# A change to a kernel

A Trainium2 kernel in Tile. Each change is traced through the code before it is run; then its result is given, and at the end why.

## The inputs

From the reference program:

~~~python
D_MODEL = 1024
BATCH = 1
SEQ = 2048
DEPTH = 1
D_MIX = D_MODEL
D_MLSTM = D_MIX // 2
D_POOL = D_MIX - D_MLSTM
N_MLSTM_HEADS = 4
HEAD_DIM = D_MLSTM // N_MLSTM_HEADS
POOL_WINDOWS = (2, 4, 8, 16)
N_POOL_GROUPS = len(POOL_WINDOWS)
POOL_GROUP_DIM = D_POOL // N_POOL_GROUPS
N_DIRS = 2
N_GATE_COLS = N_DIRS * 2 * N_MLSTM_HEADS
D_IN_PROJ = 4 * D_MLSTM + N_GATE_COLS + D_POOL
D_FF = 4 * D_MODEL
CHUNK = 128
EPS = 1e-6
kernel_name = "hybrid_mlstm_pool_adaln_encoder"
_drawn_inputs = setup_inputs
def setup_inputs(seed: int = 0) -> dict:
    key = jax.random.key(seed)
    ks = jax.random.split(key, 17)
    f32 = jnp.float32
    H = N_MLSTM_HEADS
    def nrm(k, shape, scale):
        return jax.random.normal(k, shape, f32) * scale
    x = nrm(ks[0], (BATCH, SEQ, D_MODEL), 1.0)
    c = nrm(ks[1], (BATCH, D_MODEL), 1.0)
    w_ada = nrm(ks[2], (DEPTH, D_MODEL, 6 * D_MODEL), D_MODEL ** -0.5)
    b_ada = nrm(ks[3], (DEPTH, 6 * D_MODEL), 0.02)
    g_mix = 1.0 + nrm(ks[4], (DEPTH, D_MODEL), 0.05)
    w_in = nrm(ks[5], (DEPTH, D_MODEL, D_IN_PROJ), D_MODEL ** -0.5)
    b_igate = nrm(ks[6], (DEPTH, N_DIRS, H), 0.1)
    b_fgate = (jnp.broadcast_to(jnp.linspace(3.0, 6.0, H, dtype=f32), (DEPTH, N_DIRS, H))
               + nrm(ks[7], (DEPTH, N_DIRS, H), 0.1))
    g_head = 1.0 + nrm(ks[8], (DEPTH, D_MLSTM), 0.05)
    w_pool = nrm(ks[9], (DEPTH, N_POOL_GROUPS, POOL_GROUP_DIM, POOL_GROUP_DIM), POOL_GROUP_DIM ** -0.5)
    pool_scale = 1.0 + nrm(ks[10], (DEPTH, D_POOL), 0.1)
    w_out = nrm(ks[11], (DEPTH, D_MIX, D_MODEL), D_MIX ** -0.5)
    g_ffn = 1.0 + nrm(ks[12], (DEPTH, D_MODEL), 0.05)
    w_ff1 = nrm(ks[13], (DEPTH, D_MODEL, D_FF), D_MODEL ** -0.5)
    w_ff2 = nrm(ks[14], (DEPTH, D_FF, D_MODEL), D_FF ** -0.5)
    g_final = 1.0 + nrm(ks[15], (D_MODEL,), 0.05)
    return {"x": x, "c": c, "w_ada": w_ada, "b_ada": b_ada, "g_mix": g_mix, "w_in": w_in,
            "b_igate": b_igate, "b_fgate": b_fgate, "g_head": g_head, "w_pool": w_pool,
            "pool_scale": pool_scale, "w_out": w_out, "g_ffn": g_ffn, "w_ff1": w_ff1,
            "w_ff2": w_ff2, "g_final": g_final}
def setup_inputs(seed=0):
    import zlib
    import numpy as np
    out = dict(_drawn_inputs(seed))
    spreads = {}
    factors = {'b_igate': 8.0, 'g_head': 5.602}
    for name, (base, spread) in spreads.items():
        noise = np.random.default_rng([zlib.crc32(name.encode()), seed]).standard_normal(out[name].shape)
        drawn = base * np.exp(spread * noise) if base else spread * noise
        out[name] = __import__('jax').numpy.asarray(drawn.astype(out[name].dtype))
    for name, factor in factors.items():
        out[name] = (out[name] * factor).astype(out[name].dtype)
    return out
~~~

## The kernel

This version passes the check below. Parts that the changes do not touch are left out, as marked.

~~~python
from contextlib import ExitStack
import concourse.bass as bass
import concourse.tile as tile
from concourse import mybir
from concourse.masks import make_identity
from concourse._compat import with_exitstack
F32 = mybir.dt.float32
F32R = mybir.dt.float32r
BF16 = mybir.dt.bfloat16
AF = mybir.ActivationFunctionType
ALU = mybir.AluOpType
PSUM = bass.MemoryType.PSUM
DRAM = bass.MemoryType.DRAM
P = 128
D = 1024
T = 2048
KT = D // P
NT = T // P
NB = T // 512
H = 4
# ... lines 21 to 27 left out
VG = 272
@with_exitstack
def block_kernel(ctx, tc, x, x_t, cb, w_ada, b_ada, g_mix, g_ffn, g_head, p_scale, w_col, w_vg,
                 w_v2, w_o, w_1, w_2, w_pool, b_gate, edge, g_fin, out):
    nc = tc.nc
    ve, sc, gp, pe, dma = nc.vector, nc.scalar, nc.gpsimd, nc.tensor, nc.sync.dma_start
    def asf(ap):
        return ap.bitcast(F32)
    dram = ctx.enter_context(tc.tile_pool(name="dram", bufs=1, space=DRAM))
    const = ctx.enter_context(tc.tile_pool(name="const", bufs=1))
    big = ctx.enter_context(tc.tile_pool(name="big", bufs=7))
    mix = ExitStack()
    wev = mix.enter_context(tc.tile_pool(name="wev", bufs=3))
    big8 = mix.enter_context(tc.tile_pool(name="big8", bufs=1))
    wq = mix.enter_context(tc.tile_pool(name="wq", bufs=2))
    wp = mix.enter_context(tc.tile_pool(name="wp", bufs=2))
    psA = mix.enter_context(tc.tile_pool(name="psA", bufs=2, space=PSUM))
    def raw(name, n=D):
        t = wp.tile([P, D], F32, tag="raw", name=name, bufs=3)
# ... lines 47 to 59 left out
    def small(name, src, n):
        t = const.tile([P, n], F32, name=name)
        dma(t, src)
        return t
    c_bc = wp.tile([P, D], F32, tag="bc", name="c_bc", bufs=1)
# ... lines 65 to 67 left out
    s1 = const.tile([P, KT], F32, name="s1")
    s2 = const.tile([P, KT], F32, name="s2")
    G2 = const.tile([P, 2, P], F32, name="G2")
    rstd2 = const.tile([P, NT], F32, name="rstd2")
    def late_consts():
        return (small("gffn", g_ffn, KT), small("ghead", g_head, H), small("pscale", p_scale, 4),
                small("bgate", b_gate, 2))
    dma_act = nc.scalar.dma_start
    qk_d = [[dram.tile([P, 2, 512], F32, name=f"qkd{h}_{b}") for b in range(NB)] for h in range(H)]
# ... lines 77 to 90 stand in the diff
    def mod_sum(j, w):
        ve.scalar_tensor_tensor(w, w, 1.0, c_bc, ALU.mult, ALU.mult, accum_out=mod[:, j:j + 1])
    def mod_col(j):
        w = raw(f"ada{j}")
        dma(w, w_ada[j])
        mod_sum(j, w)
        ve.tensor_tensor(mod[:, j:j + 1], mod[:, j:j + 1], bada[:, j:j + 1], ALU.add)
    def rstd_of(dst, ss, n):
        m = dst.shape[1]
        gp.tensor_scalar(dst, ss, 1.0 / n, EPS, ALU.mult, ALU.add)
        gp.tensor_tensor(dst, dst, mhalf[:, :m], ALU.pow)
    Hh, Hl = [None] * NB, [None] * NB
    with tc.tile_pool(name="pv", bufs=1) as pv, tc.tile_pool(name="psV", bufs=2, space=PSUM) as psV:
        ts = []
        for i in range(4):
            t = pv.tile([P, D], F32, tag="xt", name=f"xt{i}", bufs=4)
# ... lines 107 to 109 left out
        gmix = small("gmix", g_mix, KT)
        ada = []
        for k in range(0, KT, 2):
            w = big.tile([P, 4, D], F32, tag="big", name=f"ada_{k}")
# ... lines 114 to 116 left out
            if k == 0:
                vraw = big.tile([P, 4 * D], F32, tag="big", name="vraw")
                vgr = vraw[:, :KT * VG].rearrange("p (a n) -> p a n", a=KT)
                dma(vgr, w_vg)
            if k == 2:
                v2r = [vraw[:, KT * VG:KT * VG + D], raw("v2r")]
# ... lines 123 to 127 left out
        for n in range(2):
            q = slice(512 * n, 512 * n + 512)
            ps = tp(f"c{n}")
            pe.matmul(ps, ones[0:1, :], c_row[:, q], start=True, stop=True)
            sc.activation(sgc[:, q], ps, AF.Sigmoid)
            ve.tensor_tensor(c_bc[:, q], ps, sgc[:, q], ALU.mult)
        bsc = pv.tile([P, KT], F32, name="bsc")
        ve.tensor_scalar(bsc, bada[:, 8:16], 1.0, None, ALU.add)
        def stats(i, t):
            ss = rstd2[:, i:i + 1]
            junk = evt(f"jk{i}").bitcast(BF16)
            ins = sc.activation(junk[:, :D], t, AF.Square, accum_out=ss)
            if i == 0:
                tc.keep_in_program_order(ins)
            rstd_of(ss, ss, D)
# ... lines 143 to 149 stand in the diff
                i = 4 * b + j
                t = raw(f"xs{i}")
                dma(t, x[i * P:(i + 1) * P, :])
                ve.tensor_scalar(dg[:, j], ident, stats(i, t), None, ALU.mult)
            h_tiles(b)
            xk = []
            for q in range(4):
                t = pv.tile([P, 2, 512], F32, tag="xt", name=f"xk{b}_{q}", bufs=4)
# ... lines 158 to 165 left out
        def split_k(b, k, src):
            hf = pv.tile([P, 512], F32, tag="hf", name=f"hf{b}_{k}", bufs=2)
            sc.activation(hf, src, AF.Identity, bias=mod[:, k:k + 1], scale=s1[:, k:k + 1])
            sc.copy(Hh[b][:, k, :], hf)
            ve.tensor_tensor(Hl[b][:, k, :], hf, asf(Hh[b][:, k, :]), ALU.subtract)
# ... lines 171 to 176 left out
        def norm_later(b, rb, xk, k):
            ve.tensor_tensor(xk[k], xk[k], rb, ALU.mult)
            split_k(b, k, xk[k])
        vgh, vgl, v2h, v2l = [], [], [], []
        def vg_weights(p2):
            hh = pv.tile([P, 2, VG], F32R, name=f"vgh{p2}")
            hl = pv.tile([P, 2, VG], F32R, name=f"vgl{p2}")
            r = vgr[:, 2 * p2:2 * p2 + 2]
            tc.keep_in_program_order(sc.copy(hh, r))
            ve.tensor_tensor(hl, r, asf(hh), ALU.subtract)
            vgh.extend((hh[:, 0], hh[:, 1]))
            vgl.extend((hl[:, 0], hl[:, 1]))
        def v2_weights(p4):
            hh = wq.tile([P, 4, 256], F32R, tag="whi", name=f"v2h{p4}")
            hl = wq.tile([P, 4, 256], F32R, tag="wlo", name=f"v2l{p4}")
            tc.keep_in_program_order(sc.copy(hh, v2r[p4]))
            ve.tensor_tensor(hl, v2r[p4], asf(hh), ALU.subtract)
            v2h.extend(hh[:, a] for a in range(4))
            v2l.extend(hl[:, a] for a in range(4))
        vacc = {}
        def vg_mm(i, k):
# ... lines 198 to 206 left out
            hh, hl = Hh[b][:, k, j * P:(j + 1) * P], Hl[b][:, k, j * P:(j + 1) * P]
            st, en = k == 0, k == KT - 1
            pe.matmul(pa[:, :VG], hh, vgh[k], start=st, stop=False)
            pe.matmul(pb[:, :256], hh, v2h[k], start=st, stop=False)
            pe.matmul(pa[:, :VG], hh, vgl[k], start=False, stop=False)
            pe.matmul(pb[:, :256], hh, v2l[k], start=False, stop=False)
# ... lines 213 to 257 left out
    def gate_rows(pg):
# ... lines 259 to 261 left out
        ps = tp("gT")
# ... lines 263 to 267 left out
        sc.activation(t0, t0, AF.Exp, scale=-1.0)
        sc.activation(t0, t0, AF.Ln, bias=1.0)
# ... lines 270 to 281 left out
        ps = tp("gL")
        pe.transpose(ps[0:1, 0:P], lasts[:, 0:1], ident)
        pe.transpose(ps[0:1, P:2 * P], lasts[:, 1:2], ident)
        rows = pg.tile([1, 4, P], F32, name="g_rows")
# ... lines 286 to 298 left out
        ps = tp("gM")
# ... lines 300 to 313 left out
        sc.activation(a, u, AF.Exp, bias=mp)
# ... lines 315 to 317 left out
        sc.activation(wk, v, AF.Exp, bias=ul)
        sc.activation(m_, m_, AF.Exp, scale=-1.0)
# ... lines 320 to 322 left out
        ps = tp("gC")
# ... lines 324 to 332 left out
        ps = tp("gD")
        pe.matmul(ps[:, 0:P], ones, dd, start=True, stop=True)
        ve.tensor_copy(decb, ps[:, 0:P])
    def col_weights(ci):
        r = raw(f"wr{ci}").rearrange("p (k n) -> p k n", k=KT)
        dma(r, w_col[ci])
        hh = wq.tile([P, KT, P], F32R, tag="whi", name=f"wh{ci}")
        hl = wq.tile([P, KT, P], F32R, tag="wlo", name=f"wl{ci}")
        sc.copy(hh, r)
        ve.tensor_tensor(hl, r, asf(hh), ALU.subtract)
        return hh, hl
    def col_mm(ci, b, w):
        hh, hl = w
        ps = mm(f"c{ci}_{b}")
        for k in range(KT):
            pe.matmul(ps, hh[:, k], Hh[b][:, k], start=k == 0, stop=False)
            pe.matmul(ps, hh[:, k], Hl[b][:, k], start=False, stop=False)
            pe.matmul(ps, hl[:, k], Hh[b][:, k], start=False, stop=k == KT - 1)
            if k in (2, 5, 7):
                yield
        return ps
    def mod_row(j0):
        return mod_d[j0:j0 + KT, :].rearrange("(o a) n -> o (a n)", o=1).broadcast_to([P, D])
    with tc.tile_pool(name="pu", bufs=2) as pu, tc.tile_pool(name="psU", bufs=2, space=PSUM) as psU:
        wpl = pu.tile([P, 4, P], F32, name="wpl", bufs=1)
        dma(wpl, w_pool)
        edgec = pu.tile([P, 64], F32, name="edgec", bufs=1)
        dma(edgec, edge)
        pgs = ExitStack()
        pg = pgs.enter_context(tc.tile_pool(name="pg", bufs=1))
        gates = gate_rows(pg)
        w = col_weights(15)
        for g in (3, 2, 1, 0):
            win = WIN[g]
            hw = win // 2
            u = pu.tile([P, T + 16], F32, tag="u", name=f"u{g}")
            gp.memset(u[:, 0:8], 0.0)
            gp.memset(u[:, T + 8:T + 16], 0.0)
            for b in range(NB):
# ... lines 372 to 380 left out
                sc.copy(u[:, 8 + 512 * b:8 + 512 * b + 512], ps)
# ... lines 382 to 384 left out
            s = pu.tile([P, T + 16], F32, tag="s", name=f"s{g}", bufs=1)
            n = T + 15
            ve.tensor_tensor(s[:, 0:n], u[:, 0:n], u[:, 1:n + 1], ALU.add)
            d = 2
            while d < win:
                n -= d
                ve.tensor_tensor(s[:, 0:n], s[:, 0:n], s[:, d:n + d], ALU.add)
                d *= 2
            s = s[:, 8 - hw:8 - hw + T]
            ve.tensor_tensor(s[:, 0:8], s[:, 0:8], edgec[:, 16 * g:16 * g + 8], ALU.mult)
# ... lines 395 to 401 stand in the diff
            for n in range(2):
                ps = psU.tile([P, 512], F32, tag="y", name=f"wof{g}_{n}")
                pe.matmul(ps, wpl[:, g], wr[:, 512 * n:512 * n + 512], start=True, stop=True)
                e = evt(f"woe{g}_{n}")[:, :512]
                sc.copy(e, ps)
                dma(wo_d[g][:, 512 * n:512 * n + 512], e)
            for j in MODS[g]:
                mod_col(j)
        pgs.close()
        for k in range(KT):
            ve.scalar_tensor_tensor(s2[:, k:k + 1], mod[:, 32 + k:33 + k], 1.0, gffn[:, k:k + 1],
                                    ALU.add, ALU.mult)
    with tc.tile_pool(name="ps_", bufs=2) as sp, tc.tile_pool(name="psS", bufs=1, space=PSUM) as psS:
        def qk_proj(h, C):
            def k_post(b, ps):
                vt = sp.tile([P, 4, 129], F32, tag="va", name=f"va{h}_{b}", bufs=2)
                dma(vt, v_d[b][h])
                e = evt(f"k{h}_{b}")[:, :512]
                sc.copy(e, ps)
                dma(qk_d[h][b][:, 1, :], e)
                yield
# ... lines 423 to 428 left out
                kb = sp.tile([P, 4, P], F32, tag="kb", name=f"kb{h}_{b}", bufs=1)
                r1 = r0 + 64
                ve.tensor_tensor(kb, pt, wkcol[:, r1:r1 + 4].unsqueeze(2).broadcast_to([P, 4, P]), ALU.mult)
                ve.tensor_tensor(kf, pt, wkcol[:, r0:r0 + 4].unsqueeze(2).broadcast_to([P, 4, P]), ALU.mult)
                dma(kw_d[h][b], kf)
                yield
                for j0 in (3, 1):
                    kv = psS.tile([P, 2, 256], F32, tag="kv", name=f"kvb{h}_{4 * b + j0}")
                    for j in (j0, j0 - 1):
# ... lines 438 to 442 left out
                        Cn = sp.tile([P, 129], F32, tag="Cb", name=f"Cb{h}_{c}", bufs=17)
                        if c == NT - 1:
                            ve.tensor_copy(Cn, kvj)
                        else:
                            ve.scalar_tensor_tensor(Cn, C[c], decb[:, r1 + j:r1 + j + 1], kvj,
                                                    ALU.mult, ALU.add)
                        C[c - 1] = Cn
                    yield
            def q_post(b, ps):
                e = evt(f"q{h}_{b}")[:, :512]
                sc.mul(e, ps, float(P) ** -0.5)
# ... lines 454 to 459 left out
            for n in range(2 * NB):
                is_k = (n < NB) == (h == 0)
                b = NB - 1 - n % NB if is_k else n % NB
# ... lines 463 to 480 left out
        def scan(h, Cb):
            X = {}
            def s0(c):
# ... lines 484 to 499 left out
                X[c].update(W=ua[:, 0], A=ua[:, 1])
            def s1(c):
                x_ = X[c]
                W, A = x_["W"], x_["A"]
# ... lines 504 to 508 left out
                sc.activation(W[:, 0], W[:, 0], AF.Exp, bias=vcol[:, r0:r0 + 1])
                sc.activation(W[:, 1], W[:, 1], AF.Exp, bias=vcol[:, 64 + r0:65 + r0])
                S = psS.tile([P, 512], F32, tag="S", name=f"S{h}_{c}")
                pe.matmul(S[:, 0:P], x_["k"], x_["q"], start=True, stop=True)
                ve.tensor_tensor(W, W, S[:, 0:P].unsqueeze(1).broadcast_to([P, 2, P]), ALU.mult)
                ve.tensor_tensor(A, A, x_["q"].unsqueeze(1).broadcast_to([P, 2, P]), ALU.mult)
            def s2(c):
                x_ = X[c]
                W, A, v = x_["W"], x_["A"], x_["v"]
                a = c % 2
                r0 = h * NT + c
                num = psS.tile([P, 2, 256], F32, tag="num", name=f"n{h}_{c}", bufs=2)
                Cf = X.get("C")
                pe.matmul(num[:, 0, 0:129], W[:, 0], v, start=True, stop=c == 0)
                if c > 0:
                    pe.matmul(num[:, 0, 0:129], A[:, 0], Cf, start=False, stop=True)
                pe.matmul(num[:, 1, 0:129], W[:, 1], v, start=True, stop=c == NT - 1)
                if c < NT - 1:
                    pe.matmul(num[:, 1, 0:129], A[:, 1], Cb[c], start=False, stop=True)
                    kv = psS.tile([P, 2, 256], F32, tag="kv", name=f"kvf{h}_{c}")[:, 0, 0:129]
                    pe.matmul(kv, x_["w"], v, start=True, stop=True)
# ... lines 530 to 532 left out
                    else:
                        ve.scalar_tensor_tensor(Cn, Cf, decb[:, r0:r0 + 1], kv, ALU.mult, ALU.add)
# ... lines 535 to 538 left out
                ve.scalar_tensor_tensor(den.unsqueeze(2), num[:, :, P:P + 1], -1.0, den.unsqueeze(2),
                                        ALU.mult, ALU.max)
                ve.reciprocal(den, den)
                if a == 0:
                    X["hm"] = sp.tile([P, 2, P], F32, tag="hm", name=f"hm{h}_{c}", bufs=2)
                    X["ss"] = sp.tile([P, 2], F32, tag="ss", name=f"hss{h}_{c}")
                hm, ss = X["hm"], X["ss"]
                ve.tensor_scalar(hm[:, a], num[:, 0, 0:P], den[:, 0:1], None, ALU.mult)
                ve.scalar_tensor_tensor(hm[:, a], num[:, 1, 0:P], den[:, 1:2], hm[:, a], ALU.mult, ALU.add)
                jk = sp.tile([P, P], BF16, tag="jk", name=f"jk{h}_{c}", bufs=1)
                sc.activation(jk, hm[:, a], AF.Square, accum_out=ss[:, a:a + 1])
                if a == 1:
                    rstd_of(ss, ss, P)
                    ve.tensor_tensor(hm, hm, ss.unsqueeze(2).broadcast_to([P, 2, P]), ALU.mult)
                    X[c]["hm"] = hm
            def s3(c):
                b, j = divmod(c, 4)
                hm = X[c]["hm"]
                pt = tp(f"hT{h}_{c}")
                pe.transpose(pt[:, 0:P], hm[:, 0], ident)
                pe.transpose(pt[:, P:2 * P], hm[:, 1], ident)
                if j == 1:
                    X["e"] = sp.tile([P, 512], F32, tag="hme", name=f"hme{h}_{b}", bufs=1)
# ... lines 562 to 568 stand in the diff
            s1(0)
            for c in range(NT + 2):
                if c + 2 < NT:
                    s0(c + 2)
                if c + 1 < NT:
                    s1(c + 1)
                yield
                if c < NT:
                    s2(c)
                yield
                if 2 <= c and c % 2 == 1:
                    s3(c - 2)
                yield
        def o_proj(h):
            w = col_weights(8 + h)
            for b in range(NB):
                ps = yield from col_mm(8 + h, b, w)
                e = evt(f"o{h}_{b}")[:, :512]
                sc.copy(e, ps)
                dma_act(o_d[b][:, h, :], e)
        def out_sums(gt1):
            for k in range(4):
                rows = [raw(f"os{h}_{k}") for h in range(2)]
                for h, src in enumerate((w_o[k], wo_d[k])):
                    dma(rows[h], src)
                yield
                for h in range(2):
                    ve.tensor_tensor(rows[h], rows[h], gt1, ALU.mult)
                    yield
                b11, b12, b21, b22 = [r[:, 512 * n:512 * n + 512] for r in rows for n in range(2)]
                for place, b in ((0, b11), (1, b21), (5, b22)):
                    dma(wot_d[place, :, k], b)
                yield
                for place, dst, x_, y_ in ((3, b11, b12, b11), (4, b12, b22, b12), (2, b22, b22, b11),
                                           (6, b21, b21, b22)):
                    ve.tensor_tensor(dst, x_, y_, ALU.subtract)
                    yield
                    dma(wot_d[place, :, k], dst)
        def chain(*gs):
            for g in gs:
                yield from g
        Cb = [None] * NT
        for _ in qk_proj(0, Cb):
# ... lines 612 to 615 left out
        sc.copy(me[0:48, 0:P], mt[0:48, 0:P])
        dma(mod_d, me[0:48, 0:P])
        gt1 = wp.tile([P, D], F32, tag="bc", name="gt1", bufs=1)
        dma(gt1, mod_row(16))
        osum = out_sums(gt1)
        for h in range(H):
            Cn = [None] * NT
            if h + 1 < H:
                fill = qk_proj(h + 1, Cn)
            else:
                fill = chain(*(o_proj(i) for i in range(H)))
# ... lines 627 to 630 left out
                    next(fill, None)
                if h > 0 and n % 4 == 0:
                    next(osum, None)
            for _ in fill:
                pass
            Cb = Cn
    gstack.close()
    mix.close()
# ... lines 639 to 683 stand in the diff
            yield from load(rows)
            T = {}
            for n in (0, 2, 1, 3):
                x_, y_ = {0: (b12, b11), 2: (b22, b12), 1: (b22, T.get(0)), 3: (b21, T.get(1))}[n]
                T[n] = j4(f"t{n}")
                ve.tensor_tensor(T[n], x_, y_, ALU.subtract)
                yield
                dma(stores[n], T[n])
        def w_sums(c, k):
            def load(rows):
                for h in range(2):
                    dma(rows[h], w_2[8 * c + 4 * h + k])
                for _ in range(4):
                    yield
                ve.tensor_tensor(rows[0], rows[0], gt2, ALU.mult)
                yield
                dma(tw_d[c][0, :, k], rows[0][:, 0:512])
                ve.tensor_tensor(rows[1], rows[1], gt2, ALU.mult)
                yield
# ... lines 703 to 710 stand in the diff
        def product(ps, A, B, start):
            (ah, al), (bh, bl) = A, (B[:, 0], B[:, 1])
            for k in range(4):
                for n, (a, b) in enumerate(((ah, bh), (ah, bl), (al, bh))):
# ... lines 715 to 758 stand in the diff
                elif i == 3:
                    self.c22 = e2(f"{n}c22")
# ... lines 761 to 772 stand in the diff
            EARLY = {-2: (0, 0), 1: (0, 1), 3: (1, 1), 9: (1, 0)}
            def residual(self, h, g):
                t = self.acc[h, g] = e2(f"{self.name}acc{h}{g}")
                dma(t, self.place(h, g))
            def post(self, i, ps, slot):
                h, g = self.PLACE[i]
                t = self.acc[h, g]
                ve.tensor_tensor(t, ps, t, ALU.add)
                if i in self.LAST:
                    self.done(i, h, g, t, slot)
            def square(self, h, g, t):
                if h not in self.ss:
                    self.ss[h] = pf.tile([P, 2], F32, tag="ss", name=f"{self.name}ss{h}", bufs=4)
                junk = pf.tile([P, 512], BF16, tag="junk", name=f"{self.name}j{h}{g}")
                sc.activation(junk, t, AF.Square, accum_out=self.ss[h][:, g:g + 1])
            def rstd(self, h):
# ... lines 789 to 812 stand in the diff
                t = 8 * self.s + 4 * h + self.j
# ... lines 814 to 922 stand in the diff
            for job in active:
# ... lines 924 to 943 stand in the diff
    def cols(v):
        return np.ascontiguousarray(v.reshape(-1, P).T)
    w_in = a["w_in"][0].reshape(KT, P, 2576).transpose(1, 0, 2)
    order = list(range(0, 1024, P)) + list(range(1536, 2048, P)) + list(range(2064, 2576, P))
    edge = np.ones((4, 16), np.float32)
    for g, w in enumerate(WIN):
        h = w // 2
# ... lines 951 to 957 left out
    d = {
        "x": a["x"][0],
        "x_t": a["x"][0].T.reshape(KT, P, NB, 512).transpose(2, 0, 1, 3),
        "cb": a["c"],
        "w_ada": a["w_ada"][0].T.reshape(48, P, D),
# ... lines 963 to 970 left out
        "w_o": a["w_out"][0].reshape(KT, P, D),
        "w_1": a["w_ff1"][0].reshape(KT, P, NF, P).transpose(2, 1, 0, 3).reshape(NF, P, D),
        "w_2": a["w_ff2"][0].reshape(NF, P, D),
        "w_pool": a["w_pool"][0].transpose(2, 0, 1),
        "b_gate": bg,
        "edge": np.broadcast_to(edge.reshape(1, 64), (P, 64)),
        "g_fin": a["g_final"].reshape(1, D),
    }
    return {k: np.ascontiguousarray(v, dtype=v.dtype) for k, v in d.items()}
def kernel(**inputs):
# ... lines 981 to 984 left out
    arrays, args = {}, []
    for name, v in _layout({k: np.asarray(v) for k, v in inputs.items()}).items():
        arrays[f"in_{name}"] = v
        args.append(nc.dram_tensor(f"in_{name}", v.shape, mybir.dt.from_np(v.dtype),
                                   kind="ExternalInput").ap())
    args.append(nc.dram_tensor("out_0_dram", _OUT, F32, kind="ExternalOutput").ap())
    with tile.TileContext(nc) as tc:
        block_kernel(tc, *args)
    r = run_bass_kernel_spmd(nc, [arrays], core_ids=[0])
    return r.results[0]["out_0_dram"].reshape(1, T, D)
~~~

## The check

Each version is built for the chip and then run in the instruction-level simulator with its race detector on. The run must end, and the outputs must be finite and agree with the reference within bounds. A version can fail by a data race, a semaphore race, a deadlock, NaN or inf, wrong values, a read of memory that it has not written, or a refusal by the build. The simulator fills memory that was never written with NaN and refuses most reads of bytes that still belong to an earlier tile. Tile gives a tile its slot at its first write; tiles of one tag take their slots in the order in which the code first writes them, while other ready work may be reordered; a deadlock over slots is found when the kernel is built.

## Change 1, to the kernel above

~~~diff
--- before.py
+++ after.py
@@ -77,14 +77,13 @@
     kw_d = [[dram.tile([P, 4, P], F32, name=f"kwd{h}_{b}") for b in range(NB)] for h in range(H)]
     v_d = [dram.tile([H, P, 4, 129], F32, name=f"vd{b}") for b in range(NB)]
     o_d = [dram.tile([P, H, 512], F32, name=f"od{b}") for b in range(NB)]
-    hm_d = [dram.tile([P, H, 512], F32, name=f"hmd{b}") for b in range(NB)]
-    yb_d = [dram.tile([P, 4, 512], F32, name=f"ybd{b}") for b in range(NB)]
+    y_d = [dram.tile([P, KT, 512], F32, name=f"yd{b}") for b in range(NB)]
     ua_d = dram.tile([H * NT, 2, 2, P], F32, name="uad")
     mod_d = dram.tile([48, P], F32, name="modd")
     wot_d = dram.tile([7, P, 4, 512], F32, name="wotd")
     wo_d = [dram.tile([P, D], F32, name=f"wod{g}") for g in range(4)]
     xa_d = [[dram.tile([P, 2, D], F32, name=f"xad{c}_{q}") for q in range(8)] for c in range(4)]
-    h2_d = [dram.tile([P, KT, 512], F32, name=f"h2d{b}") for b in range(NB)]
+    h2_d = [dram.tile([2, P, KT, 512], F32, name=f"h2d{s}") for s in range(2)]
     th_d = [dram.tile([4, P, 4, 512], F32, name=f"thd{s}") for s in range(2)]
     tw_d = [dram.tile([7, P, 4, 512], F32, name=f"twd{c}") for c in range(4)]
     a_d = [[dram.tile([4, P, 2, 8, P], F32, name=f"ad{c}_{s}") for s in range(2)] for c in range(4)]
@@ -143,7 +142,7 @@
             return ss
         def h_tiles(b):
             Hh[b] = big.tile([P, KT, 512], F32R, tag="big", name=f"Hh{b}")
-            Hl[b] = (big8 if b == NB - 1 else big).tile([P, KT, 512], F32R, tag="big", name=f"Hl{b}")
+            Hl[b] = (big if b else big8).tile([P, KT, 512], F32R, tag="big", name=f"Hl{b}")
         def later_block(b):
             dg = evt(f"dg{b}")[:, :512].rearrange("p (j n) -> p j n", j=4)
             for j in range(4):
@@ -395,7 +394,7 @@
             ve.tensor_tensor(s[:, T - 8:T], s[:, T - 8:T], edgec[:, 16 * g + 8:16 * g + 16], ALU.mult)
             ve.scalar_tensor_tensor(s, s, 1.0 / win, u[:, 8:8 + T], ALU.mult, ALU.subtract)
             for b in range(NB):
-                dma(yb_d[b][:, g, :], s[:, 512 * b:512 * b + 512])
+                dma(y_d[b][:, 4 + g, :], s[:, 512 * b:512 * b + 512])
             wr = raw(f"wor{g}")
             dma(wr, w_o[4 + g])
             ve.tensor_scalar(wr, wr, pscale[:, g:g + 1], None, ALU.mult)
@@ -562,7 +561,7 @@
                 e = X["e"]
                 sc.mul(e[:, (j - 1) * P:(j + 1) * P], pt[:, 0:2 * P], ghead[:, h:h + 1])
                 if j == 3:
-                    dma(hm_d[b][:, h, :], e)
+                    dma(y_d[b][:, h, :], e)
             s0(0)
             s0(1)
             yield
@@ -639,45 +638,41 @@
     BANK = "xyxzxzx"
     FIRST = (0, 1, 3)
     NP = len(BANK)
-    with (tc.tile_pool(name="prow", bufs=1) as prow, tc.tile_pool(name="pe2", bufs=10) as pe2, tc.tile_pool(name="pal", bufs=8) as pal,
-          tc.tile_pool(name="px4", bufs=2) as px4,
-          tc.tile_pool(name="pr4", bufs=4) as pr4, tc.tile_pool(name="pf", bufs=1) as pf,
-          tc.tile_pool(name="psT", bufs=2, space=PSUM) as psT,
-          tc.tile_pool(name="psF", bufs=1, space=PSUM) as psF):
+    with ExitStack() as fs:
+        def room(name, bufs=1, **kw):
+            return fs.enter_context(tc.tile_pool(name=name, bufs=bufs, **kw))
+        pe2, pal, px5, pr4, pah, pf = (room("pe2", 12), room("pal", 4), room("px5", 5), room("pr4", 4),
+                                       room("pah", 4), room("pf"))
+        psT, psF = room("psT", 2, space=PSUM), room("psF", space=PSUM)
+        fh = ExitStack()
+        half = [fh.enter_context(tc.tile_pool(name="phO", bufs=5))]
         def e2(name):
             return pe2.tile([P, 512], F32, tag="e2", name=name)
         def r4(name):
             return pr4.tile([P, D], F32, tag="r4", name=name)
-        def x4(name):
-            return px4.tile([P, D], F32, tag="x4", name=name)
-        def row(name, src):
-            t = prow.tile([P, D], F32, tag="row", name=name)
-            dma(t, src)
-            return t
+        def x5(name):
+            return px5.tile([P, D], F32, tag="x5", name=name)
         def j4(name):
-            return pf.tile([P, 512], F32, tag="s2", name=name, bufs=6)
+            return half[0].tile([P, 512], F32, tag="h2", name=name)
+        def s4(name):
+            return pf.tile([P, 512], F32, tag="s2", name=name, bufs=2)
         def bank(c, name):
             if c == "t":
                 return psT.tile([P, 512], F32, tag=c, name=name)
             return psF.tile([P, 512], F32, tag=c, name=name, bufs={"x": 3, "y": 1, "z": 2}[c])
-        def split(src, name):
-            hl = pal.tile([P, 4, P], F32R, tag="al", name=f"{name}l")
-            hh = pf.tile([P, 4, P], F32R, tag="ah", name=f"{name}h", bufs=8)
-            s3 = src.rearrange("p (k n) -> p k n", k=4)
-            sc.copy(hh, s3)
-            ve.tensor_tensor(hl, s3, asf(hh), ALU.subtract)
-            return hh, hl
-        def b_operand(src, name):
-            t = big.tile([P, 2, 4, 512], F32R, tag="big", name=name)
-            for k in range(0, 4, 2):
-                r = r4(f"r{name}_{k}").rearrange("p (k n) -> p k n", k=2)
-                dma(r, src[:, k:k + 2])
-                sc.copy(t[:, 0, k:k + 2], r)
-                ve.tensor_tensor(t[:, 1, k:k + 2], r, asf(t[:, 0, k:k + 2]), ALU.subtract)
-            return t
         later = {}
         def at(slot, f, *args):
             later.setdefault(slot, []).append((f, args))
+        def high(dst, src):
+            sc.copy(dst, src)
+        def low(dst, src, hi):
+            ve.tensor_tensor(dst, src, asf(hi), ALU.subtract)
+        def b_tile(name):
+            return big.tile([P, 2, 4, 512], F32R, tag="big", name=name)
+        def b_part(r, src, k):
+            dma(r, src[:, k:k + 2])
+        def r_b(name):
+            return r4(name).rearrange("p (k n) -> p k n", k=2)
         def b_sums(load, stores):
             rows = [r4(f"j{n}") for n in range(2)]
             b11, b12, b21, b22 = [r[:, 512 * n:512 * n + 512] for r in rows for n in range(2)]
@@ -703,8 +698,16 @@
                 dma(tw_d[c][1, :, k], rows[1][:, 0:512])
                 dma(tw_d[c][5, :, k], rows[1][:, 512:])
             return b_sums(load, [tw_d[c][n, :, k] for n in (3, 2, 4, 6)])
+        def h_sums(s, k):
+            def load(rows):
+                for h in range(2):
+                    dma(rows[h].rearrange("p (h n) -> p h n", h=2),
+                        h2_d[s][:, :, 4 * h + k].rearrange("h p n -> p h n"))
+                for _ in range(4):
+                    yield
+            return b_sums(load, [th_d[s][n, :, k] for n in range(4)])
         def h_src(s):
-            lo, hi, t = h2_d[2 * s], h2_d[2 * s + 1], th_d[s]
+            lo, hi, t = h2_d[s][0], h2_d[s][1], th_d[s]
             return [lo[:, 0:4], lo[:, 4:8], t[1], t[0], t[2], hi[:, 4:8], t[3]]
         def w_src(c):
             return [tw_d[c][n] for n in range(NP)]
@@ -715,44 +718,62 @@
                     pe.matmul(ps, a[:, k], b[:, k], start=start and k == 0 and n == 0,
                               stop=k == 3 and n == 2, skip_group_check=not start)
         class Quad:
-            LOAD = {-9: 0, -7: 1}
-            READY, EARLY = {}, {}
+            LOAD = {-7: 0, -5: 1}
+            SIGM, GATE, EARLY = {}, {}, {}
+            def __init__(self):
+                self.rows, self.A, self.ps, self.acc, self.ss = {}, {}, {}, {}, {}
             def load(self, h):
-                t = self.rows[h] = (x4, r4)[h](f"{self.name}w{h}")
+                t = self.rows[h] = x5(f"{self.name}w{h}")
                 dma(t, self.src(h))
-            def prep(self, i):
-                n = self.name
-                (a11, a12), (a21, a22) = ((r[:, :512], r[:, 512:]) for r in (self.rows[0], self.rows[1]))
+            def blocks(self):
+                return [r[:, 512 * n:512 * n + 512] for r in (self.rows[0], self.rows[1]) for n in range(2)]
+            def sums_of(self, i):
                 if i == 2:
-                    self.s1, self.s2 = j4(f"{n}s1"), j4(f"{n}s2")
+                    a11, a12, a21, a22 = self.blocks()
+                    self.s1, self.s2 = s4(f"{self.name}s1"), s4(f"{self.name}s2")
                     ve.tensor_tensor(self.s1, a21, a22, ALU.add)
                     ve.tensor_tensor(self.s2, self.s1, a11, ALU.subtract)
                 elif i == 4:
+                    a11, a12, a21, a22 = self.blocks()
                     ve.tensor_tensor(a21, a11, a21, ALU.subtract)
                 elif i == 5:
+                    a11, a12, a21, a22 = self.blocks()
                     ve.tensor_tensor(self.s2, a12, self.s2, ALU.subtract)
-                src = (a11, a12, self.s2, self.s1, a21, self.s2, a22)[i] if i > 1 else (a11, a12)[i]
-                self.A[i] = split(src, f"{n}{i}")
+            def operand(self, i):
+                if i < 2:
+                    src = self.rows[0][:, 512 * i:512 * i + 512]
+                else:
+                    a11, a12, a21, a22 = self.blocks()
+                    src = {2: self.s2, 3: self.s1, 4: a21, 5: self.s2, 6: a22}[i]
+                return src.rearrange("p (k n) -> p k n", k=4)
+            def high_of(self, i):
+                hh = pah.tile([P, 4, P], F32R, tag="ah", name=f"{self.name}{i}h")
+                high(hh, self.operand(i))
+                self.A[i] = hh
+            def low_of(self, i):
+                hl = pal.tile([P, 4, P], F32R, tag="al", name=f"{self.name}{i}l")
+                low(hl, self.operand(i), self.A[i])
+                self.A[i] = (self.A[i], hl)
         class First(Quad):
             def __init__(self, s, c, i):
+                super().__init__()
                 self.s, self.c, self.i = s, c, i
                 self.name = f"f{s}{c}{i}"
-                self.rows, self.A, self.ps = {}, {}, {}
             def src(self, h):
                 return w_1[8 * self.c + 4 * h + self.i]
+            def out_(self, t, src, k, h):
+                sc.activation(t, src, AF.Relu)
+                sc.activation(t, t, AF.Square)
+                dma_act(a_d[self.c][self.s][:, :, h, 4 * k + self.i, :].rearrange("j p t -> p j t"),
+                        t.rearrange("p (j t) -> p j t", j=4))
             def post(self, i, ps, slot):
                 n = self.name
-                def out_(t, src, k, h):
-                    sc.activation(t, src, AF.Relu)
-                    sc.activation(t, t, AF.Square)
-                    dma_act(a_d[self.c][self.s][:, :, h, 4 * k + self.i, :].rearrange("j p t -> p j t"),
-                            t.rearrange("p (j t) -> p j t", j=4))
                 if i == 0:
                     self.c11 = e2(f"{n}c11")
                     sc.copy(self.c11, ps)
                 elif i == 1:
                     ve.tensor_tensor(self.c11, ps, self.c11, ALU.add)
-                    out_(self.c11, self.c11, 0, 0)
+                    at(slot + 1, self.out_, self.c11, self.c11, 0, 0)
                 elif i == 2:
                     self.c12 = e2(f"{n}c12")
                     sc.copy(self.c12, ps)
@@ -761,12 +782,12 @@
                     sc.copy(self.c22, ps)
                 elif i == 4:
                     ve.tensor_tensor(self.c22, ps, self.c22, ALU.add)
-                    out_(self.c22, self.c22, 1, 1)
+                    at(slot + 1, self.out_, self.c22, self.c22, 1, 1)
                 elif i == 5:
                     ve.tensor_tensor(self.c12, ps, self.c12, ALU.add)
-                    out_(self.c12, self.c12, 0, 1)
+                    at(slot + 1, self.out_, self.c12, self.c12, 0, 1)
                 else:
-                    out_(e2(f"{n}c21"), ps, 1, 0)
+                    self.out_(e2(f"{n}c21"), ps, 1, 0)
         class Tokens(Quad):
             PLACE = ((0, 0), (0, 0), (0, 1), (1, 1), (1, 1), (0, 1), (1, 0))
             LAST = (1, 4, 5, 6)
@@ -789,24 +810,25 @@
                 ss = self.ss[h]
                 gp.tensor_tensor(ss[:, 0:1], ss[:, 0:1], ss[:, 1:2], ALU.add)
                 rstd_of(ss[:, 0:1], ss[:, 0:1], D)
-                return ss[:, 0:1]
         class Out(Tokens):
-            LOAD = {-11: 0, -9: 1}
-            READY = {-8: 0, -5: 1}
-            KS = ((0, 1), (4, 5), (2, 3), (6, 7))
+            LOAD = {-9: 0, -7: 1}
+            SIGM = {-6: 0, -4: 1}
+            GATE = {-5: 0, -3: 1}
             def __init__(self, s, j):
+                super().__init__()
                 self.s, self.j = s, j
                 self.name = f"o{s}{j}"
-                self.rows, self.A, self.ps, self.acc, self.ss = {}, {}, {}, {}, {}
                 self.ob, self.hf = {}, {}
+                self.js = slice(j * P, (j + 1) * P)
             def load(self, h):
-                b, js = 2 * self.s + h, slice(self.j * P, (self.j + 1) * P)
-                t = self.rows[h] = (x4, r4)[h](f"{self.name}y{h}")
+                b = 2 * self.s + h
+                t = self.rows[h] = x5(f"{self.name}y{h}")
                 self.ob[h] = j4(f"{self.name}ob{h}")
-                for dst, src in ((self.ob[h], o_d), (t[:, :512], hm_d), (t[:, 512:], yb_d)):
-                    dma(dst.rearrange("p (k n) -> p k n", k=4), src[b][:, :, js])
-            def ready(self, h):
+                dma(self.ob[h].rearrange("p (k n) -> p k n", k=4), o_d[b][:, :, self.js])
+                dma(t.rearrange("p (k n) -> p k n", k=KT), y_d[b][:, :, self.js])
+            def sigm(self, h):
                 sc.activation(self.ob[h], self.ob[h], AF.Sigmoid)
+            def gate(self, h):
                 ya = self.rows[h][:, :512]
                 ve.tensor_tensor(ya, ya, self.ob[h], ALU.mult)
             def place(self, h, g):
@@ -814,109 +836,133 @@
                 return x[t * P:(t + 1) * P, 512 * g:512 * g + 512]
             def done(self, i, h, g, t, slot):
                 at(slot + 1, dma, xa_d[0][4 * self.s + self.j][:, h, 512 * g:512 * g + 512], t)
-                self.square(h, g, t)
+                at(slot + 1, self.square, h, g, t)
                 if i < 5:
                     return
-                r = self.rstd(h)
-                def scaled():
-                    for a in (self.acc[h, 0], self.acc[h, 1]):
-                        sc.mul(a, a, r)
-                at(slot + 3, scaled)
+                at(slot + 1, self.rstd, h)
+                at(slot + 2, self.scaled, h)
                 if h:
                     for m in range(4):
-                        at(slot + 6 + m // 2, self.turn, m)
-                    for m in range(2):
-                        at(slot + 7 + m, self.sums, m, slot + 9 + m)
+                        at(slot + 3 + m, self.turn, m)
+                        at(slot + 5 + m, self.put, m)
+                    if not self.s:
+                        for m in range(2):
+                            at(slot + 6 + m, self.sums, m)
+            def scaled(self, h):
+                for a in (self.acc[h, 0], self.acc[h, 1]):
+                    sc.mul(a, a, self.ss[h][:, 0:1])
             def turn(self, m):
                 pt = bank("t", f"{self.name}t{m}")
                 hf = self.hf[m] = j4(f"{self.name}hf{m}")
-                for a, k in enumerate(self.KS[m]):
+                for a in range(2):
+                    k = 2 * m + a
                     c = slice(256 * a, 256 * a + 256)
                     for h in range(2):
                         pe.transpose(pt[:, 256 * a + P * h:256 * a + P * h + P],
                                      self.acc[h, k // 4][:, k % 4 * P:k % 4 * P + P], ident)
                     sc.activation(hf[:, c], pt[:, c], AF.Identity, bias=mod[:, 24 + k:25 + k],
                                   scale=s2[:, k:k + 1])
-                k = self.KS[m][0]
-                hv = hf.rearrange("p (k h n) -> p k h n", k=2, h=2)
+            def put(self, m):
+                hv = self.hf[m].rearrange("p (k h n) -> p k h n", k=2, h=2)
                 for h in range(2):
-                    dma_act(h2_d[2 * self.s + h][:, k:k + 2, self.j * P:(self.j + 1) * P], hv[:, :, h])
-            def sums(self, m, slot):
-                lo, hi = (self.hf[2 * m + n].rearrange("p (k h n) -> p k h n", k=2, h=2) for n in range(2))
+                    dma(h2_d[self.s][h, :, 2 * m:2 * m + 2, self.js], hv[:, :, h])
+            def sums(self, m):
+                lo, hi = (self.hf[m + n].rearrange("p (k h n) -> p k h n", k=2, h=2) for n in (0, 2))
                 b11, b12, b21, b22 = lo[:, :, 0], lo[:, :, 1], hi[:, :, 0], hi[:, :, 1]
-                T = {}
-                for n, t in ((0, 0), (2, 0), (1, 1), (3, 1)):
-                    if n in (0, 1):
-                        tile_ = j4(f"{self.name}T{m}{t}").rearrange("p (z k n) -> p z k n", z=2, k=2)
-                    T[n] = tile_[:, n // 2]
-                    x_, y_ = {0: (b12, b11), 2: (b22, b12), 1: (b22, T[0]), 3: (b21, T.get(1))}[n]
-                    ve.tensor_tensor(T[n], x_, y_, ALU.subtract)
-                k = self.KS[2 * m][0]
+                t = r4(f"{self.name}T{m}").rearrange("p (z k n) -> p z k n", z=4, k=2)
+                for n, x_, y_ in ((0, b12, b11), (2, b22, b12), (1, b22, t[:, 0]), (3, b21, t[:, 1])):
+                    ve.tensor_tensor(t[:, n], x_, y_, ALU.subtract)
+                at(now[0] + 2, self.put_sums, m, t)
+            def put_sums(self, m, t):
                 for n in range(4):
-                    at(slot, dma, th_d[self.s][n, :, k:k + 2, self.j * P:(self.j + 1) * P], T[n])
+                    dma(th_d[self.s][n, :, 2 * m:2 * m + 2, self.js], t[:, n])
         class Second(Tokens):
             def __init__(self, c, s, j):
+                super().__init__()
                 self.c, self.s, self.j = c, s, j
                 self.q = 4 * s + j
                 self.name = f"g{c}{s}{j}"
-                self.rows, self.A, self.ps, self.acc, self.ss = {}, {}, {}, {}, {}
             def src(self, h):
                 return a_d[self.c][self.s][self.j, :, h].rearrange("p k t -> p (k t)")
             def place(self, h, g, c=None):
                 return xa_d[self.c if c is None else c][self.q][:, h, 512 * g:512 * g + 512]
             def done(self, i, h, g, t, slot):
                 if self.c < 3:
-                    at(slot + 2, dma, self.place(h, g, self.c + 1), t)
+                    at(slot + 1, dma, self.place(h, g, self.c + 1), t)
                     return
-                self.square(h, g, t)
-                if i < 5:
-                    return
-                r = self.rstd(h)
+                at(slot + 1, self.square, h, g, t)
+                if i >= 5:
+                    at(slot + 1, self.rstd, h)
+                    at(slot + 2, self.final, h)
+            def final(self, h):
                 row_ = (8 * self.s + 4 * h + self.j) * P
-                def scaled():
-                    for g in range(2):
-                        q = slice(512 * g, 512 * g + 512)
-                        a = self.acc[h, g]
-                        ve.scalar_tensor_tensor(a, a, r, gfin[:, q], ALU.mult, ALU.mult)
-                        dma(out[row_:row_ + P, q], a)
-                at(slot + 1, scaled)
+                for g in range(2):
+                    q = slice(512 * g, 512 * g + 512)
+                    a = self.acc[h, g]
+                    ve.scalar_tensor_tensor(a, a, self.ss[h][:, 0:1], gfin[:, q], ALU.mult, ALU.mult)
+                    dma(out[row_:row_ + P, q], a)
         sets = [([Out(s, j) for s in range(2) for j in range(4)], [wot_d[n] for n in range(NP)], "ob")]
         sets += [([First(s, c, i) for c in range(4) for i in range(4)], h_src(s), f"hb{s}") for s in range(2)]
         sets += [([Second(c, s, j) for s in range(2) for j in range(4)], w_src(c), f"wb{c}") for c in range(4)]
         quads = [(q, m) for m in range(len(sets)) for q in sets[m][0]]
         END = NP * len(quads)
-        swap = {n: quads[n + 1][1] for n in range(len(quads) - 1) if quads[n + 1][1] != quads[n][1]}
-        jobs, t = {}, NP * 9
-        for job in [(w_sums, c, k) for c in range(4) for k in range(4)]:
-            if NP * 22 < t < NP * 25:
-                t = NP * 25
+        ops = {m: {} for m in range(len(sets))}
+        now = [0]
+        parts = {}
+        def load_part(m, i, k):
+            parts[m, i, k] = r_b(f"r{sets[m][2]}_{i}{k}")
+            dma(parts[m, i, k], sets[m][1][i][:, k:k + 2])
+        def high_part(m, i, k):
+            if k == 0:
+                ops[m][i] = b_tile(f"{sets[m][2]}_{i}")
+            high(ops[m][i][:, 0, k:k + 2], parts[m, i, k])
+        def low_part(m, i, k):
+            low(ops[m][i][:, 1, k:k + 2], parts.pop((m, i, k)), ops[m][i][:, 0, k:k + 2])
+        def stage(m, i, t):
+            for n, k in enumerate((0, 2)):
+                at(t - 1 + n, load_part, m, i, k)
+                at(t + 1 + n, high_part, m, i, k)
+                at(t + 2 + n, low_part, m, i, k)
+        def operand(m, i):
+            for k in (0, 2):
+                load_part(m, i, k)
+                high_part(m, i, k)
+                low_part(m, i, k)
+        for n in range(len(quads) - 1):
+            if quads[n + 1][1] != quads[n][1]:
+                for i in range(NP):
+                    stage(quads[n + 1][1], i, NP * n + 2 * i)
+        for i in (5, 6):
+            stage(0, i, 2 * i - 8)
+        SWAP = NP * 10 + 3
+        jobs, t = {}, SWAP
+        for job in [(h_sums, 1, k) for k in range(4)] + [(w_sums, c, k) for c in range(4) for k in range(4)]:
+            for q in (23, 39):
+                if NP * q - 9 < t < NP * (q + 2):
+                    t = NP * (q + 2)
             jobs[t] = job
             t += 10
         active = []
-        ops = {m: {} for m in range(len(sets))}
-        def operand(m, i):
-            ops[m][i] = b_operand(sets[m][1][i], f"{sets[m][2]}_{i}")
         def step(t):
+            now[0] = t
             near = [(t - NP * n, n) + quads[n] for n in range(max(0, (t - 14) // NP), len(quads))
-                    if t - NP * n >= -11]
+                    if t - NP * n >= -9]
             for d, n, q, m in near:
                 if d >= 0 and d % 2 == 0 and d // 2 < NP:
                     i = d // 2
                     if i in FIRST:
                         q.ps[BANK[i]] = bank(BANK[i], f"{q.name}{BANK[i]}")
-                    product(q.ps[BANK[i]], q.A[i], ops[m][i], i in FIRST)
+                    product(q.ps[BANK[i]], q.A.pop(i), ops[m][i], i in FIRST)
                     q.post(i, q.ps[BANK[i]], t)
             for d, n, q, m in near:
-                if d in q.LOAD:
-                    q.load(q.LOAD[d])
+                for when, f in ((q.LOAD, q.load), (q.SIGM, "sigm"), (q.GATE, "gate")):
+                    if d in when:
+                        (f if callable(f) else getattr(q, f))(when[d])
                 if d in q.EARLY:
                     q.residual(*q.EARLY[d])
-                if d in q.READY:
-                    q.ready(q.READY[d])
-                if d % 2 == 0 and 0 <= (d + 6) // 2 < NP:
-                    q.prep((d + 6) // 2)
-                if n in swap and d % 2 and 0 <= (d - 1) // 2 < NP:
-                    operand(swap[n], (d - 1) // 2)
+                for f, ahead in ((q.low_of, 3), (q.high_of, 4), (q.sums_of, 5)):
+                    if (d + ahead) % 2 == 0 and 0 <= (d + ahead) // 2 < NP:
+                        f((d + ahead) // 2)
             if t in jobs:
                 f, *args = jobs[t]
                 active.append(f(*args))
@@ -924,20 +970,28 @@
                 next(job, None)
             for f, args in later.pop(t, ()):
                 f(*args)
-        for t in range(-11, 0):
+        for n in range(3):
+            x5(f"none{n}")
+        for t in range(-9, 0):
+            if t % 2:
+                operand(0, (t + 9) // 2)
             step(t)
-            if t % 2 == 0:
-                operand(0, (t + 10) // 2)
-        operand(0, 5)
-        operand(0, 6)
-        gt2 = row("gt2", mod_row(40))
-        for t in range(END + NP):
-            if t == NP * 40 - 8:
-                gfin = row("gfin", g_fin.broadcast_to([P, D]))
-            step(t)
-        for t in sorted(later):
-            for f, args in later.pop(t):
-                f(*args)
+        gt2 = gfin = None
+        with tc.manual_schedule():
+            for t in range(END + NP):
+                if t == SWAP:
+                    fh.close()
+                    prow = room("prow")
+                    half[0] = room("phF", 4)
+                    gt2 = prow.tile([P, D], F32, tag="row", name="gt2")
+                    dma(gt2, mod_row(40))
+                if t == NP * 40 - 8 + 3 * NP * 8:
+                    gfin = prow.tile([P, D], F32, tag="row", name="gfin")
+                    dma(gfin, g_fin.broadcast_to([P, D]))
+                step(t)
+            for t in sorted(later):
+                for f, args in later.pop(t):
+                    f(*args)
 _OUT = (T, D)
 def _layout(a):
     import numpy as np
~~~

### Trace

1. Hunks, in order.
   - DRAM: `hm_d` and `yb_d` merge into `y_d` [P, 8, 512]; `h2_d` becomes two tiles [2, P, KT, 512].
   - `h_tiles`: `Hl0` instead of `Hl3` goes to `big8`.
   - Two stores are redirected to `y_d[b][:, 4 + g]` and `y_d[b][:, h]`.
   - The feed-forward pools become `pe2` 12, `pal` 4, `px5` 5, `pr4` 4, `pah` 4, `pf`, and `phO` 5. `phF` 4 and `prow` replace `phO` at SWAP.
   - `s4` is new: tag "s2", `bufs=2`, for each quad's s1 and s2 (earlier `j4` with 6).
   - `split`/`b_operand` are cut into timed high/low pieces. `h_sums` is added. `post`, `done`, `turn`, `put` and `sums` are delayed through `at`.
   - `step` has new offsets, and the main loop sits inside `tc.manual_schedule()`.

2. Does `y_d` keep the layout? The pool rows go to k = 4..7 and the head rows to 0..3. `Out.load` reads `y_d[b][:, :, self.js]` into `p (k n)` with k = 8, so columns 0..511 are heads and 512..1023 are pool groups, as the old two loads gave. Every plane is written before the mixing pools close. Closed.

3. Does `big` hold? Four `ada` tiles and `vraw` come first, then `Hh0`..`Hh3` and `Hl1`..`Hl3` use seven slots, with `Hl0` in `big8`. The count stays at seven long-lived tiles, and `big8` closes with `mix`, after the last `col_mm`. Nothing new arises.

4. SBUF. Old feed-forward pools in KiB: 4 + 20 + 16 + 8 + 16 + (12 + 16 + 1) = 93. New before SWAP: 24 + 8 + 20 + 16 + 8 + 10 + (4 + 1) = 91. After SWAP, 10 gives way to 4 + 8, again 93. There is no growth.

5. The calendar. Quad n has d = t − 7n, and product i runs at d = 2i, one product per step. From `((q.low_of, 3), (q.high_of, 4), (q.sums_of, 5))`: sums at d = 2i − 5, high at 2i − 4, low at 2i − 3.

6. Tag "ah", 4 slots: allocated at product − 4, last read by the product. The fourth allocation back has its product in the same step, and the product loop stands before the preparation loop. It fits exactly. Tag "al": three steps, four slots; it fits.

7. Tag "x5", 5 slots. For Out, row 0 lives from −9 to 5 (`sums_of(5)` reads a12) and row 1 from −7 to 9. Five back from row 0 of n is row 1 of n − 3, which ended at 9 − 21 = −12, before −9. Five back from row 1 is row 0 of n − 2, which ended at 5 − 14 = −9, before −7. The three `none` tiles are never written, so by the stated rule they take no slot.

8. Tag "h2" in `phO`, 5 slots, per Out quad: ob0 at d −9..−5, ob1 −7..−3, hf0..hf3 from 15, 16, 17, 18 to at most 18, 19, 19, 20. In the frame of n, the ob tiles of n + 3 live 12..16 and 14..18. hf3 at 18 is allocated in `later`, after the gate of ob1. At most five are live. The last Out quad (n = 7) puts its final tile at 49 + 12 + 8 = 69, before SWAP = 73, so `fh.close()` leaves no later user.

9. Tag "r4", 4 slots. Staged parts load at consecutive steps and live three steps. At t = 175 a job takes two rows while (6,0) and (6,2) of the n = 23 swap are live: four. Jobs last ten steps and the gaps avoid the other staging. h2 and th of half 0 are stored by t = 42 and first staged at 48.

10. PSUM: x is held over d 0..12 with three buffers, y within one step, z over 6..10 with two, t two. That is eight banks. Tag "e2": the Out accumulators live at most 18 steps, with reuse after 21. `ss`: reuse after 14 steps, life 9. `gfin` replaces `gt2` at t = 440, after the last job at about 317.

11. Tag "s2", `bufs=2`: `self.s1, self.s2 = s4(...), s4(...)`, both first written in `sums_of(2)`, at d = 4 − 5 = −1. Later readers of s1: high and low of operand 3, at d = 2 and 3. Readers of s2: operand 2 at d = 0 and 1, then `ve.tensor_tensor(self.s2, a12, self.s2, ALU.subtract)` at d = 5, high of operand 5 at d = 6, and low of operand 5 at d = 10 − 3 = 7.

12. Is s2 of quad n − 1 free when quad n writes its own? Quad n at d = −1 is quad n − 1 at d = 6. First trip:
    - t = −1: quad 0 writes s1 and s2, filling both slots.
    - t = 3: last read of quad 0's s1.
    - t = 6: quad 0 runs `high_of(5)`, then quad 1 runs `sums_of(2)`. Its s1 takes the slot freed at 3; its s2 finds no slot.
    - t = 7: quad 0 runs `low_of(5)`, the last reader of the slot that quad 1's s2 needs.

    Three buffers are live at t = 6 and the tag has two. The same holds at t = 13, and for a middle trip such as n = 30: its s2 is wanted at t = 209 and the one of quad 29 is read at 210.

13. Could reordering close this? Both instructions are on VectorE: the blocked `ve.tensor_tensor(self.s2, self.s1, a11, ...)` and the later `low`. The Trainium skill describes VectorE's queue as strict FIFO, so the engine cannot pass the blocked write. A free scheduler could put quad 0's `low` first, since it needs only operand 5 and an "al" slot. Yet both lie inside `with tc.manual_schedule():`, whose name indicates that written order is kept; its exact rule is not printed. With written order, the write waits on a release behind it in the same stream.

14. Values, briefly. `h_sums` pairs k with 4 + k and forms the same four sums as `sums`. `sums_of(4)` alters a21 at d = 3, after s1 used it. Gate h = 1 at d = −3 precedes a21's first read at −1. `square`, `rstd` and `scaled` are queued in that order. No wrong value appears.

15. Weighing: layouts, space, PSUM and the other tags close. The s2 tag is one buffer short from the second quad on, certain if manual scheduling keeps code order, and avoided only if the scheduler may still hoist the low part. The forecast is a slot deadlock, found when the kernel is built.

Verdict before the run: it deadlocks (chance of passing: 27 in 100).

### Result

The version deadlocked.

~~~text
DeadlockException: Deadlock detected!
Tile o01s2_6937 (needed by I-6939, InstTensorTensor from kernel.py::735) is waiting for a slot of tag 's2' of pool 'pf' (bufs=2); all of that tag's slots are held by o00s2_6815, o01s1_6936.
If the tiles on a line above must be live at the same time, raise bufs= for their tag or give some of them another tag.
  line 1045, in kernel: with tile.TileContext(nc) as tc:
~~~

## Trying a fix

Step 12 found this: at t = 6 `o01s2` finds both buffers of "s2" held by `o00s2` and `o01s1`. Writing operand 5 over a12, whose other reads end at d = -1, frees `s2` at d = 5; a third buffer would cost 2 KiB.

~~~diff
--- before.py
+++ after.py
@@ -739,5 +739,5 @@
                 elif i == 5:
                     a11, a12, a21, a22 = self.blocks()
-                    ve.tensor_tensor(self.s2, a12, self.s2, ALU.subtract)
+                    ve.tensor_tensor(a12, a12, self.s2, ALU.subtract)
             def operand(self, i):
                 if i < 2:
@@ -745,5 +745,5 @@
                 else:
                     a11, a12, a21, a22 = self.blocks()
-                    src = {2: self.s2, 3: self.s1, 4: a21, 5: self.s2, 6: a22}[i]
+                    src = {2: self.s2, 3: self.s1, 4: a21, 5: a12, 6: a22}[i]
                 return src.rearrange("p (k n) -> p k n", k=4)
             def high_of(self, i):
~~~

The old s2 is last read at d = 5, one step before the next quad asks for both buffers, and the difference is unchanged. Row 0 now lives to d = 7. Tag "x5" reuses it for row 1 two quads later, for `Out` in that same step, but `near` visits the older quad first, so the read is written before the load. No space is added. A second fault hidden behind the deadlock is the main risk. Chance of passing: 70 in 100.

The patched version passed the check.

The run confirms that two buffers of "s2" suffice once `s2` ends at d = 5, and that row 0 still fits "x5" at d = 7; the patched version was not run on a chip. The patch cures the fault for the check. It gives up slack in "x5": for `Out`, row 1 two quads later must wait for `low_of(5)`. A third buffer was not run.

## Why change 1 failed

A slot is held until its tile's last access, and where written order is kept a first write that needs a slot cannot wait for an access that stands behind it on the same engine. The message names the holders, `o00s2` and `o01s1`; the deadlock bears out that inside `tc.manual_schedule()` the last read of `o00s2`, written one step later, was not moved ahead of that write. Before the change the tag had `bufs=6` and the loop stood outside that block.

On a chip. The build stops while the instructions are being ordered, so no program exists and nothing reaches a chip.

The trace in hindsight. The forecast was right, and steps 11 and 12 decided it. Step 13 rested on a guess, that `tc.manual_schedule()` keeps written order; the deadlock fits that, and its open doubt is settled for this build: hoisting the low part did not save it. The patched version keeps every pool and buffer count of the change, so its pass agrees with the closing of the other tags in steps 6 to 10, though its row 0 lives two steps longer than step 7 counts.

To carry over. When a software-pipelined loop runs in written order, compare, for each tag, a tile's first write with the last access of the earlier tile whose slot it needs, in steps and in issue order within a step.
